# A change to a kernel

A Trainium2 kernel in raw Bass. Each change is traced through the code before it is run; then its result is given, and at the end why.

## The inputs

From the reference program:

~~~python
D_MODEL = 1024
BATCH = 1
SEQ = 256
DEPTH = 2
CHUNK = 64
Q_BLOCK = 128
MLA_HEADS = 8
MLA_Q_LORA = 384
MLA_KV_LORA = 256
MLA_NOPE_DIM = 64
MLA_ROPE_DIM = 32
MLA_V_DIM = 64
ROPE_THETA = 10000.0
SWA_Q_HEADS = 8
SWA_KV_HEADS = 2
SWA_HEAD_DIM = 64
SWA_WINDOW = 128
SWA_WINDOW_CHUNKS = SWA_WINDOW // CHUNK
DENSE_FF = 2816
N_EXPERTS = 8
TOP_K = 2
EXPERT_FF = 3584
N_DENSE = (DEPTH + 1) // 2
N_MOE = DEPTH // 2
N_BRANCHES = 2
RMS_EPS = 1e-6
NEG_INF = -1e30
IN_SIZES = (
    MLA_Q_LORA,
    MLA_KV_LORA,
    MLA_ROPE_DIM,
    SWA_Q_HEADS * SWA_HEAD_DIM,
    SWA_KV_HEADS * SWA_HEAD_DIM,
    SWA_KV_HEADS * SWA_HEAD_DIM,
    N_BRANCHES * D_MODEL,
)
IN_COLS = sum(IN_SIZES)
IN_OFFSETS = [int(v) for v in np.cumsum(IN_SIZES)[:-1]]
kernel_name = "hybrid_mla_swa_sink_moe_streaming"
_drawn_inputs = setup_inputs
def setup_inputs(seed: int = 0) -> dict:
    key = jax.random.key(seed)
    ks = jax.random.split(key, 32)
    f32 = jnp.float32
    def nrm(k, shape, fan_in):
        return jax.random.normal(k, shape, f32) * (fan_in ** -0.5)
    def gain(k, shape):
        return 1.0 + 0.1 * jax.random.normal(k, shape, f32)
    return {
        "x": jax.random.normal(ks[0], (BATCH, SEQ, D_MODEL), f32),
        "g_attn_norm": gain(ks[1], (DEPTH, D_MODEL)),
        "w_in": nrm(ks[2], (DEPTH, D_MODEL, IN_COLS), D_MODEL),
        "b_gate": 0.1 * jax.random.normal(ks[3], (DEPTH, N_BRANCHES * D_MODEL), f32),
        "g_q_norm": gain(ks[4], (DEPTH, MLA_Q_LORA)),
        "w_q_up": nrm(ks[5], (DEPTH, MLA_Q_LORA, MLA_HEADS * (MLA_NOPE_DIM + MLA_ROPE_DIM)), MLA_Q_LORA),
        "g_kv_norm": gain(ks[6], (DEPTH, MLA_KV_LORA)),
        "w_kv_up": nrm(ks[7], (DEPTH, MLA_KV_LORA, MLA_HEADS * (MLA_NOPE_DIM + MLA_V_DIM)), MLA_KV_LORA),
        "sinks": jax.random.normal(ks[8], (DEPTH, SWA_Q_HEADS), f32),
        "w_br_mla": nrm(ks[9], (DEPTH, MLA_HEADS * MLA_V_DIM, D_MODEL), MLA_HEADS * MLA_V_DIM),
        "w_br_swa": nrm(ks[10], (DEPTH, SWA_Q_HEADS * SWA_HEAD_DIM, D_MODEL), SWA_Q_HEADS * SWA_HEAD_DIM),
        "w_out": nrm(ks[11], (DEPTH, D_MODEL, D_MODEL), D_MODEL),
        "g_ffn_norm": gain(ks[12], (DEPTH, D_MODEL)),
        "dense_w_gate": nrm(ks[13], (N_DENSE, D_MODEL, DENSE_FF), D_MODEL),
        "dense_w_up": nrm(ks[14], (N_DENSE, D_MODEL, DENSE_FF), D_MODEL),
        "dense_w_down": nrm(ks[15], (N_DENSE, DENSE_FF, D_MODEL), DENSE_FF),
        "w_router": nrm(ks[16], (N_MOE, D_MODEL, N_EXPERTS), D_MODEL),
        "moe_w_gate": nrm(ks[17], (N_MOE, N_EXPERTS, D_MODEL, EXPERT_FF), D_MODEL),
        "moe_w_up": nrm(ks[18], (N_MOE, N_EXPERTS, D_MODEL, EXPERT_FF), D_MODEL),
        "moe_w_down": nrm(ks[19], (N_MOE, N_EXPERTS, EXPERT_FF, D_MODEL), EXPERT_FF),
        "g_final": gain(ks[20], (D_MODEL,)),
    }
def setup_inputs(seed=0):
    import zlib
    import numpy as np
    out = dict(_drawn_inputs(seed))
    spreads = {}
    factors = {'g_q_norm': 3.485, 'sinks': 2.873}
    for name, (base, spread) in spreads.items():
        noise = np.random.default_rng([zlib.crc32(name.encode()), seed]).standard_normal(out[name].shape)
        drawn = base * np.exp(spread * noise) if base else spread * noise
        out[name] = __import__('jax').numpy.asarray(drawn.astype(out[name].dtype))
    for name, factor in factors.items():
        out[name] = (out[name] * factor).astype(out[name].dtype)
    return out
~~~

## The kernel

This version passes the check below. Parts that the changes do not touch are left out, as marked.

~~~python
from contextlib import ExitStack
import concourse.bass as bass
from concourse import mybir
F32 = mybir.dt.float32
F32R = mybir.dt.float32r
I32 = mybir.dt.int32
ALU = mybir.AluOpType
ACT = mybir.ActivationFunctionType
AX = mybir.AxisListType.X
P = 128
D = 1024
SEQ = 256
NB = SEQ // P
KD = D // P
DEPTH = 2
# ... lines 16 to 21 left out
KQ, KKV = Q_LORA // P, KV_LORA // P
SW_KV, SW_D = 2, 64
FF = 2816
NE = 8
# ... lines 26 to 28 left out
SWA_SCALE = float(SW_D) ** -0.5
# ... lines 30 to 40 left out
S, SE = 3, 4
N = 512
# ... lines 43 to 53 left out
K_IDENT = K_DIST + SEQ
K_BEFORE = K_IDENT + P
K_IOTA = K_BEFORE + P
K_LOWER = K_IOTA + SEQ
K_ROW = K_LOWER + NE * NE
K_KEEP = K_ROW + NB * NE
K_SPARE = K_KEEP + NB * NE
K_ALL = K_SPARE + 2 * NB
SPARE = NE * P
G_LAYER = KD + KQ + KKV + KD
G_ATTN, G_Q, G_KV, G_FFN = 0, KD, KD + KQ, KD + KQ + KKV
# ... lines 65 to 76 left out
def trunk(nc, x, w_in, b_gate, w_q_up, w_kv_up, sinks, w_br_mla, w_br_swa, w_out, dense_w_gate, dense_w_up,
# ... lines 78 to 85 left out
        for c0, n in PROJ:
# ... lines 87 to 121 left out
    UM = len(units)
    assert UM == at[1, "ffn"]
    with ExitStack() as ctx:
        used = [(nc.sbuf_base + 31) // 32 * 32]
        def place(name, shape, dt, offset=None):
            size = 4
            for s in shape[1:]:
                size *= s
            if offset is None:
                offset = used[0]
                used[0] += (size + 31) // 32 * 32
            assert offset + size <= nc.sbuf_usable_end, (name, offset + size)
            return nc.alloc_sbuf_tensor_at(name, shape, dt, offset=offset)
        def sem(name):
            return ctx.enter_context(nc.semaphore(name))
# ... lines 137 to 139 left out
        xs = place("xs", [P, NB, D], F32)
        o_xn = used[0]
        xn = place("xn", [P, NB, D], F32)
# ... lines 143 to 146 left out
        hTh = place("hTh", [P, KD, SEQ], F32R)
        hTl = place("hTl", [P, KD, SEQ], F32R)
# ... lines 149 to 155 left out
        sg = place("sg", [P, 2, N], F32, o_o)
        av = place("av", [P, 2, N], F32, o_o + 4096)
# ... lines 158 to 162 left out
        o_g = used[0]
# ... lines 164 to 167 left out
        heTl = place("heTl", [P, KD, P], F32R, o_g + 4096)
        oe = place("oe", [P, D], F32, o_g + 8192)
        pick = place("pick", [P, NB, P], F32, o_g + 12288)
        cw = place("cw", [P, NB, P], F32, o_g + 13312)
# ... lines 172 to 177 stand in the diff
        o_kT = used[0]
        kT = place("kT", [P, HEADS, SEQ], F32)
        gfin = place("gfin", [P, D], F32, o_kT)
# ... lines 181 to 189 left out
        cst = place("cst", [P, K_ALL], F32)
        gcol = place("gcol", [P, DEPTH * G_LAYER], F32)
        sk = place("sk", [P, DEPTH, HEADS], F32)
        sk_neg = place("sk_neg", [P, DEPTH, HEADS], F32)
        ones = place("ones", [P, P], F32)
        krt = place("krt", [P, 4, NB * HALF], F32)
        st = place("st", [P, 16], F32)
        eps = place("eps", [P, 1], F32)
        nm = place("nm", [P, 2, 4], F32)
        sink_d = place("sink_d", [P, NB, HEADS], F32)
        sink_e = place("sink_e", [P, NB, HEADS], F32)
        sums = place("sums", [P, 2, NB, HEADS], F32)
# ... lines 202 to 210 stand in the diff
        rank = place("rank", [P, NB, NE], F32, o_sx + 1088)
        mask = place("mask", [P, NB, NE], F32, o_sx + 1152)
        lmax = place("lmax", [P, NB], F32, o_sx + 1216)
        pe8 = place("pe8", [P, NB, NE], F32, o_sx + 1248)
        psum8 = place("psum8", [P, NB], F32, o_sx + 1312)
        comb = place("comb", [P, NB, NE], F32, o_sx + 1344)
        pos = place("pos", [P, NB, NE], F32, o_sx + 1408)
        most = place("most", [P, 1], F32, o_sx + 1472)
# ... lines 219 to 228 left out
        A = [ctx.enter_context(nc.psum_tensor(f"A{i}", [P, N], F32)) for i in range(4)]
        T = [ctx.enter_context(nc.psum_tensor(f"T{i}", [P, N], F32)) for i in range(2)]
        DN = [ctx.enter_context(nc.psum_tensor(f"DN{i}", [P, N], F32)) for i in range(2)]
        TB = T + DN
        ident = cst[:, K_IDENT:K_IDENT + P]
        before = cst[:, K_BEFORE:K_BEFORE + P]
        raw_landed = [sem(f"raw_landed{i}") for i in range(R)]
        hi_done = sem("hi_done")
        lo_done = sem("lo_done")
        unit_used = sem("unit_used")
# ... lines 239 to 244 left out
        sink_landed = sem("sink_landed")
        rows_landed = sem("rows_landed")
        sink_negated = sem("sink_negated")
        router_landed = sem("router_landed")
        gfin_landed = sem("gfin_landed")
        bg_landed = [sem(f"bg_landed{i}") for i in range(2)]
        out_landed = sem("out_landed")
        ones_set = sem("ones_set")
        act_own = sem("act_own")
        dve_own = sem("dve_own")
# ... lines 255 to 261 stand in the diff
            return KD * (NORM_AT[n] - 1) + k
        proj_act, proj_dve = layered("proj_act"), layered("proj_dve")
# ... lines 264 to 276 left out
        mg_T, mg_hi, mg_lo = layered("mg_T"), layered("mg_hi"), layered("mg_lo")
        x_added = layered("x_added")
# ... lines 279 to 289 stand in the diff
        zero_set, zero_landed = sem("zero_set"), sem("zero_landed")
        weighed, scattered, he_landed = sem("weighed"), sem("scattered"), sem("he_landed")
        rows_landed_out, weights_known, back_landed = sem("rows_out"), sem("weights_known"), sem("back_landed")
        pool_own = sem("pool_own")
        oe_full, oe_act, oe_dve = sem("oe_full"), sem("oe_act"), sem("oe_dve")
        last_full, last_added, last_squared = sem("last_full"), sem("last_added"), sem("last_squared")
# ... lines 296 to 309 left out
        def split_hi(act, u, e=None):
            n = UNIT if u >= UM else units[u][1] * units[u][2]
            act.wait_ge(raw_landed[u % R], 16 * (u // R + 1) + times(e, 16 * EU // R))
            g = u - UM + times(e, EU) if in_main(u) else None
# ... lines 314 to 320 stand in the diff
        def split_lo(dve, u, e=None):
            n = UNIT if u >= UM else units[u][1] * units[u][2]
            dve.wait_ge(hi_done, u + 1 + times(e, EU))
            hi, lo = split_slot(u, e)
            nc.vector.tensor_tensor(lo[:, :n], raw[:, u % R, :n], hi[:, :n].bitcast(F32), ALU.subtract
                                    ).then_inc(lo_done, 1)
        class Lead:
            def __init__(self, eng, split, first, last, e=None):
                self.eng, self.split, self.next, self.last, self.e = eng, split, first, last, e
            def to(self, u):
                while self.next < min(u, self.last):
                    self.split(self.eng, self.next, self.e)
                    self.next += 1
        def split_tile(u, kk, n, c0=0, width=None, e=None):
            a = kk * n + c0
            b = a + (n if width is None else width)
            hi, lo = split_slot(u, e)
            return hi[:, a:b], lo[:, a:b]
        def product(o, hi, lo, wh, wl, start, stop):
            nc.tensor.matmul(o, hi, wh, start=start, stop=False)
            nc.tensor.matmul(o, hi, wl, start=False, stop=False)
            return nc.tensor.matmul(o, lo, wh, start=False, stop=stop)
# ... lines 343 to 348 left out
        BR = [[A[:2], A[2:]], [DN, T]]
        MB = A[:2] + T
        KV = [A[:2], DN]
        QB = T + A[:2]
        OUT = [DN, A[2:]]
        def turned(j, b):
            return T[b] if j < DG else A[2 + b]
        def down_order(j):
            if j < DG:
                return [(b, h, [DN, T][b][h]) for b in range(NB) for h in range(2)]
# ... lines 359 to 421 left out
        def _(act):
            own = [0]
            def done(ins):
                own[0] += 1
                ins.then_inc(act_own, 1)
                return own[0]
# ... lines 428 to 431 left out
            def root(n):
                for b in range(NB):
                    v = done(nc.scalar.activation(xn[:, b, :], xs[:, b, :], ACT.Square, accum_out=st[:, b:b + 1]))
                act.wait_ge(act_own, v)
                nc.scalar.activation(st[:, 2:4], st[:, 0:2], ACT.Sqrt, scale=1.0 / D, bias=eps[:]
                                     ).then_inc(norm_root, 1)
            def norm_high(n, gains, fills=range(4)):
                for i in fills:
                    act.wait_ge(norm_T, 4 * (NORM_AT[n] - 2) + i + 1)
                    for kk in range(2):
                        k = 2 * i + kk
                        nc.scalar.activation(hTh[:, k, :], TB[i][:, kk * SEQ:(kk + 1) * SEQ], ACT.Copy,
                                             scale=gcol[:, gains + k:gains + k + 1]).then_inc(norm_hi, 1)
# ... lines 445 to 457 left out
            for l in range(DEPTH):
# ... lines 459 to 560 left out
                for f in range(NF):
# ... lines 562 to 570 left out
                    if f == 4:
                        act.wait_ge(gate_added[l], 4)
# ... lines 573 to 581 stand in the diff
                    act.wait_ge(gate_added[l], 6 + 2 * n)
# ... lines 583 to 586 left out
                for i in range(4):
                    lead.to(at[l, "out"] + (1 if i < 2 else 3))
                    act.wait_ge(mg_T[l], i + 1)
# ... lines 590 to 598 stand in the diff
                    u0 = at[0, "ffn"]
                    for j in range(DG + 1):
# ... lines 601 to 603 left out
                        if j < DG:
                            act.wait_ge(unit_used, u + 2)
# ... lines 606 to 610 left out
                        if j:
                            m = min(N, FF - (j - 1) * N)
                            for b in range(NB):
                                q = NB * (j - 1) + b
                                act.wait_ge(ff_T[0], q + 1)
# ... lines 616 to 629 stand in the diff
                for kk in range(4):
                    k = 4 * i + kk
                    c = G_LAYER + G_FFN + k
                    nc.scalar.activation(heTh[:, k, :], T[i][:, kk * P:(kk + 1) * P], ACT.Copy,
                                         scale=gcol[:, c:c + 1]).then_inc(he_hi, 1)
            def expert(base, n, e, following):
# ... lines 636 to 665 left out
                act.wait_ge(unit_used, base + EU + e * EU)
                nc.scalar.activation(oe[:, 0:N], DN[0][:], ACT.Copy).then_inc(oe_act, 1)
# ... lines 668 to 670 left out
            def last_root():
                nc.scalar.activation(st[:, 14:15], eps[:], ACT.Sqrt)
                for b in range(NB):
                    low, high, below = (st[:, 3 * b + i:3 * b + i + 1] for i in range(3))
# ... lines 675 to 690 stand in the diff
            more = act.value_load(flag[0:1, 0:1], min_val=0, max_val=1)
            with act.If(more < 1):
                last_root()
            with act.Else():
                act.wait_ge(unit_used, UM + NE * EU)
# ... lines 696 to 699 left out
                act.wait_ge(x_added[1], X_AGAIN + 4 * NE)
                last_root()
        @block.vector
        def _(dve):
            own = [0]
            def done(ins):
                own[0] += 1
                ins.then_inc(dve_own, 1)
                return own[0]
            def settle():
                dve.wait_ge(dve_own, own[0])
# ... lines 711 to 722 left out
            def invert(n):
                dve.wait_ge(norm_root, NORM_AT[n])
                nc.vector.reciprocal(st[:, 12:14], st[:, 2:4]).then_inc(norm_inv, 1)
                dve.wait_ge(norm_inv, NORM_AT[n])
            def norm_low(n, gains, fills=range(4)):
                for i in fills:
                    dve.wait_ge(norm_hi, split_of(n, 2 * i + 2))
                    for kk in range(2):
                        k = 2 * i + kk
                        nc.vector.scalar_tensor_tensor(
                            hTl[:, k, :], TB[i][:, kk * SEQ:(kk + 1) * SEQ], gcol[:, gains + k:gains + k + 1],
                            hTh[:, k, :].bitcast(F32), ALU.mult, ALU.subtract).then_inc(norm_lo, 1)
            nc.vector.memset(ones[:], 1.0).then_inc(ones_set, 1)
            nc.vector.memset(eps[:], EPS).then_inc(ones_set, 1)
            for l in range(DEPTH):
# ... lines 738 to 884 left out
                def merged_low(half):
                    for i in range(2 * half, 2 * half + 2):
                        lead.to(at[l, "out"] + (1 if i < 2 else 3))
                        dve.wait_ge(mg_hi[l], i + 1)
                        nc.vector.tensor_tensor(hTl[:, 2 * i:2 * i + 2, :],
                                                MB[i][:].rearrange("p (k t) -> p k t", k=2),
                                                hTh[:, 2 * i:2 * i + 2, :].bitcast(F32), ALU.subtract
                                                ).then_inc(mg_lo[l], 1)
                for kind in range(2):
                    for n in range(2):
# ... lines 895 to 903 stand in the diff
                        dve.wait_ge(gate_ready[l], 4 * n + 4)
# ... lines 905 to 909 left out
                        if kind:
                            dve.wait_ge(gated[l], 4 + 2 * (n + 1))
                            for b in range(NB):
# ... lines 913 to 928 stand in the diff
                        u = u0 + group_at(j)
                        lead.to(u + (4 if j < DG else 1))
# ... lines 931 to 950 left out
                        for g in {0: [], DG - 1: [], DG: [DG - 1, DG]}.get(j, [j]):
                            if g == DG:
                                lead.to(at[1, "in"] + 1)
                            for i, (b, h, bank) in enumerate(down_order(g)):
                                if i == 3:
                                    dve.wait_ge(unit_used, u0 + down_at(g - 1, DG) + (2 if g < DG else m // SEQ))
                                else:
                                    dve.wait_ge(down_done, 3 * (g - 1) + i + 1)
                                c = xs[:, b, h * N:(h + 1) * N]
# ... lines 960 to 1010 stand in the diff
                dve.wait_ge(selected, chosen_before + 1)
                for b in range(NB):
                    nc.vector.tensor_scalar(pick[:, b], cst[:, K_IOTA + turn * P:K_IOTA + (turn + 1) * P],
                                            posc[:, b:b + 1], None, ALU.is_equal).then_inc(picked, 1)
            def weigh(turn, col, chosen_before, placed=False):
                if not placed:
                    nc.vector.tensor_copy(posc[:], pos[:, :, bass.ds(col, 1)].rearrange("p b a -> p (b a)")
                                          ).then_inc(selected, 1)
                nc.vector.tensor_copy(combc[:], comb[:, :, bass.ds(col, 1)].rearrange("p b a -> p (b a)")
                                      ).then_inc(selected, 1)
                dve.wait_ge(selected, chosen_before + (1 if placed else 2))
                for b in range(NB):
                    nc.vector.tensor_scalar(cw[:, b], cst[:, K_IOTA + turn * P:K_IOTA + (turn + 1) * P],
                                            posc[:, b:b + 1], combc[:, b:b + 1], ALU.is_equal, ALU.mult
                                            ).then_inc(weighed, 1)
# ... lines 1026 to 1039 left out
            def add_spread(b, banks, full, value, added):
                for h in range(2):
                    dve.wait_ge(full, value + h)
                    c = xs[:, b, h * N:(h + 1) * N]
                    nc.vector.tensor_tensor(c, banks[h][:], c, ALU.add).then_inc(added, 1)
            def expert(base, n, e, following):
                ahead = Lead(dve, split_lo, base, base + EU + (S if following else 0), e)
                ahead.next += S
                for j in range(EG + 1):
                    u = base + group_at(j)
                    ahead.to(u + (5 if j < EG else 2))
                    if j:
# ... lines 1052 to 1059 stand in the diff
                        dve.wait_ge(silu_done[1], EG * n + j + 1 + e * EG)
                        nc.vector.tensor_tensor(av[:, j % 2], A[2 + j % 2][:], sg[:, j % 2], ALU.mult
# ... lines 1062 to 1067 left out
                ahead.to(base + EU + S)
                if n == 0 and e:
# ... lines 1070 to 1079 stand in the diff
                dve.wait_ge(x_added[1], X_AGAIN)
                for b in range(NB):
                    add_spread(b, A[2 * b:], last_full, 2 * b + 1, last_added)
            def last_rows():
                dve.wait_ge(gfin_landed, 16)
                for b in range(NB):
                    dve.wait_ge(norm_root, NORM_AT[4] + b)
                    nc.vector.reciprocal(st[:, 12 + b:13 + b], st[:, 8 + b:9 + b]).then_inc(norm_inv, 1)
                    dve.wait_ge(norm_inv, NORM_AT[4] + b)
                    nc.vector.scalar_tensor_tensor(gout[:, b, :], xs[:, b, :], st[:, 12 + b:13 + b], gfin[:],
                                                   ALU.mult, ALU.mult).then_inc(rows_ready, 1)
            more = dve.value_load(flag[0:1, 0:1], min_val=0, max_val=1)
            with dve.If(more < 1):
                last_adds()
                last_rows()
# ... lines 1095 to 1102 stand in the diff
                    expert(UM + NE * EU, NE, e, False)
                    for b in range(NB):
                        add_spread(b, DN, oe_full, 2 * b + 1 + e * 4, x_added[1])
                dve.wait_ge(x_added[1], X_AGAIN + 4 * NE)
                last_rows()
        @block.tensor
        def _(pe):
            def turn_x(n, x_there, halves):
                for i in range(4):
                    if i % 2 == 0:
                        pe.wait_ge(x_there, halves[i // 2])
                    for kk in range(2):
                        for b in range(NB):
                            k = 2 * i + kk
                            last = nc.tensor.transpose(TB[i][:, (kk * NB + b) * P:(kk * NB + b + 1) * P],
                                                       xs[:, b, k * P:(k + 1) * P], ident)
                    last.then_inc(norm_T, 1)
# ... lines 1120 to 1132 left out
            def stir(count):
                for i in range(count):
                    nc.tensor.matmul(A[3][:, 0:P], ones[:], ones[:], start=True, stop=True)
# ... lines 1136 to 1150 left out
            for l in range(DEPTH):
# ... lines 1152 to 1308 left out
                def projected(n, half):
                    pe.wait_ge(mg_lo[l], 2 * half + 2)
                    columns(at[l, "out"] + 2 * half + n, 4 * half, 4, KD, N, hTh, hTl, OUT[n])
# ... lines 1312 to 1321 left out
                projected(0, 0)
# ... lines 1323 to 1332 stand in the diff
                        n = min(N, FF - j * N)
                        u = u0 + group_at(j)
                        if j < DG:
                            if j:
                                pe.wait_ge(silu_done[0], NB * j)
                            for h in range(2):
                                pe.wait_ge(norm_lo, split_of(2, 4 * (h + 1)))
# ... lines 1340 to 1357 left out
                        if j:
# ... lines 1359 to 1361 left out
                            for r in range(kt // 2):
                                pe.wait_ge(lo_done, ud + r + 1)
                                for i, (b, h, bank) in enumerate(down_order(j)):
                                    for kk in range(2):
                                        k = 2 * r + kk
                                        wh, wl = split_tile(ud + r, kk, D, h * N, N)
                                        last = product(bank[:], aTh[:, b, k, :], aTl[:, b, k, :], wh, wl,
                                                       k == 0, k == kt - 1)
                                    if i == 3:
# ... lines 1371 to 1398 stand in the diff
                    k = 4 * i + kk
                    for b in range(NB):
                        last = nc.tensor.matmul(T[i][:, kk * P:(kk + 1) * P], xn[:, b, k * P:(k + 1) * P],
# ... lines 1402 to 1413 left out
            def expert(base, n, e, following):
                def products(u, h, bank):
                    pe.wait_ge(lo_done, u + 1 + e * EU)
                    for kk in range(4):
                        k = 4 * h + kk
# ... lines 1419 to 1431 stand in the diff
                        pe.wait_ge(ff_ready[1], EG * n + j + e * EG)
# ... lines 1433 to 1436 left out
                        if following and j == EG:
                            pe.wait_ge(he_lo, 8 * n + 12 + e * 8)
# ... lines 1439 to 1456 left out
                    if j:
# ... lines 1458 to 1462 left out
                        for i in range(2):
                            pe.wait_ge(lo_done, ud + i + 1 + e * EU)
                            for kk in range(2):
                                k = 2 * i + kk
                                for h in range(2):
                                    wh, wl = split_tile(ud + i, kk, D, h * N, N, e)
                                    last = product(DN[h][:], aTh[:, q, k, :], aTl[:, q, k, :], wh, wl,
                                                   j == 1 and k == 0, j == EG and k == 3)
                            last.then_inc(unit_used, 1)
# ... lines 1472 to 1479 stand in the diff
            pe.wait_ge(oe_dve, NE)
# ... lines 1481 to 1494 left out
        def _(pool):
# ... lines 1496 to 1508 left out
            def done(ins):
                own[0] += 1
                ins.then_inc(pool_own, 1)
            def settle():
                pool.wait_ge(pool_own, own[0])
# ... lines 1514 to 1529 left out
            for r in range(2):
# ... lines 1531 to 1537 left out
                done(pool.tensor_tensor(row_sum[:], row_sum[:], spare, ALU.add))
                settle()
# ... lines 1540 to 1545 stand in the diff
                                            xn[:, b, :], None).then_inc(scattered, 16)
# ... lines 1547 to 1552 stand in the diff
                of_turn(r, row_out, row_sum[:])
                done(pool.tensor_copy(slot_out[:, r, :], row_sum[:]))
                of_turn(r, kept_comb, back_w[:, r, :])
            pool.sem_inc(weights_known, 1)
# ... lines 1557 to 1632 left out
~~~

## The check

Each version is built for the chip and then run in the instruction-level simulator with its race detector on. The run must end, and the outputs must be finite and agree with the reference within bounds. A version can fail by a data race, a semaphore race, a deadlock, NaN or inf, wrong values, a read of memory that it has not written, or a refusal by the build. The simulator fills memory that was never written with NaN and refuses most reads of bytes that still belong to an earlier tile. The race detector takes semaphore waits and drains, with what follows from them, as order. Queue order serves between TensorE's matmuls and transposes, except in the row-tile case below; on another engine it does not order a compute instruction's write after an earlier compute instruction's read, whatever the distance. It also counts as data races, when nothing orders them, two engines on one PSUM bank and 32-partition quadrant, reads included; two matmuls from different row tiles of one tiling mode into one bank and quadrant; and two Pool instructions in which different Q7 cores both read or both write the same 16 partitions, the cores being counted from each operand's start partition. A wait on an engine's compute instruction covers its earlier compute instructions. Most reads of SBUF or PSUM bytes last written under another tensor's name are refused, padding included.

## Change 1, to the kernel above

~~~diff
--- before.py
+++ after.py
@@ -172,6 +172,7 @@
         cwT = place("cwT", [P, SEQ], F32, o_g + 14336)
         gout = place("gout", [P, NB, D], F32, o_g)
         xT = place("xT", [P, KD + KD * SEQ], F32, o_g)
+        xf = place("xf", [P, 2, NB, 4, P], F32, o_g)
         o_qT = used[0]
         qT = place("qT", [P, HEADS, SEQ], F32)
         back = [place(f"back{b}", [P, 2, D], F32, o) for b, o in enumerate((o_pj, o_qT))]
@@ -202,9 +203,7 @@
         rsum = place("rsum", [P, HEADS], F32)
         on = place("on", [P, N], F32)
         wr = place("wr", [P, KD, NE], F32)
-        wrh = place("wrh", [P, KD, NE], F32R)
-        wrl = place("wrl", [P, KD, NE], F32R)
-        lgT = place("lgT", [P, SEQ], F32, o_kT + 4096)
+        wrg = place("wrg", [P, KD, NE], F32)
         lg = place("lg", [P, NB, NE], F32, o_sx)
         above = place("above", [P, NB, NE, NE], F32, o_sx + 64)
         ties = place("ties", [P, NB, NE, NE], F32, o_sx + 576)
@@ -255,7 +254,7 @@
         def layered(name):
             return [sem(f"{name}{l}") for l in range(DEPTH)]
         norm_root, norm_inv = sem("norm_root"), sem("norm_inv")
-        NORM_AT = {0: 1, 2: 2, 1: 3, 3: 4, 4: 5}
+        NORM_AT = {0: 1, 2: 2, 1: 3, 3: 4, 4: 6}
         rows_ready = sem("rows_ready")
         norm_T, norm_hi, norm_lo = sem("norm_T"), sem("norm_hi"), sem("norm_lo")
         def split_of(n, k):
@@ -279,11 +278,12 @@
         silu_done, ff_ready = layered("silu_done"), layered("ff_ready")
         ff_T, ff_hi, ff_lo = layered("ff_T"), layered("ff_hi"), layered("ff_lo")
         down_done = sem("down_done")
-        wr_hi, wr_lo = sem("wr_hi"), sem("wr_lo")
-        logits_done, logits_out, logits_T = sem("logits_done"), sem("logits_out"), sem("logits_T")
+        wr_gained, half_out = sem("wr_gained"), sem("half_out")
+        turned_out = sem("turned_out")
+        logits_done = sem("logits_done")
         mask_ready, counted = sem("mask_ready"), sem("counted")
         lmax_ready, lexp_done = sem("lmax_ready"), sem("lexp_done")
-        routed, selected = sem("routed"), sem("selected")
+        routed, selected, comb_ready = sem("routed"), sem("selected"), sem("comb_ready")
         picked, gathered = sem("picked"), sem("gathered")
         he_hi, he_lo = sem("he_hi"), sem("he_lo")
         cw_T, cw_out = sem("cw_T"), sem("cw_out")
@@ -314,7 +314,7 @@
             if g is not None and g >= SE:
                 act.wait_ge(unit_used, UM + g - SE + 1)
             elif g == S:
-                act.wait_ge(logits_done, 1)
+                act.wait_ge(unit_used, UM)
             elif u >= S:
                 act.wait_ge(unit_used, u - S + 1 + times(e, EU))
             nc.scalar.activation(split_slot(u, e)[0][:, :n], raw[:, u % R, :n], ACT.Copy).then_inc(hi_done, 1)
@@ -573,9 +573,6 @@
                         bias_chunk(l, 3)
                 lead.to(at[l, "br"] + 3)
                 probs_out(NF - 1)
-                if l == 1:
-                    act.wait_ge(router_landed, 16)
-                    nc.scalar.activation(wrh[:], wr[:], ACT.Copy).then_inc(wr_hi, 1)
                 for n in range(2):
                     if n:
                         o_high(3)
@@ -590,9 +587,9 @@
                     nc.scalar.activation(hTh[:, 2 * i:2 * i + 2, :], MB[i][:].rearrange("p (k t) -> p k t", k=2),
                                          ACT.Copy).then_inc(mg_hi[l], 1)
                 lead.to(at[l, "ffn"] + 2)
-                norm_high(2 + l, l * G_LAYER + G_FFN)
-                root(2 + l)
                 if l == 0:
+                    norm_high(2, G_FFN)
+                    root(2)
                     lead.to(at[0, "ffn"] + 4)
                     act.wait_ge(norm_inv, NORM_AT[2])
                 if l == 0:
@@ -616,14 +613,41 @@
                                 nc.scalar.activation(aTh[:, b, :m // P, :],
                                                      turned(j, b)[:, :m].rearrange("p (k t) -> p k t", t=P),
                                                      ACT.Copy).then_inc(ff_hi[0], 1)
+            def square_half(b, h, x_there, value):
+                act.wait_ge(x_there, value)
+                nc.scalar.activation((sg, av)[h][:, b, :], xs[:, b, h * N:(h + 1) * N], ACT.Square,
+                                     accum_out=st[:, 3 * b + h:3 * b + h + 1]).then_inc(last_squared, 1)
+            def root_of(b, squares):
+                low, high, below = (st[:, 3 * b + i:3 * b + i + 1] for i in range(3))
+                act.wait_ge(last_squared, squares)
+                nc.scalar.activation(below, low, ACT.Identity, scale=1.0 / D, bias=eps[:]).then_inc(last_squared, 1)
+                act.wait_ge(last_squared, squares + 1)
+                nc.scalar.activation(st[:, 8 + b:9 + b], high, ACT.Sqrt, scale=1.0 / D, bias=below
+                                     ).then_inc(norm_root, 1)
+            def turned_rows(h, b):
+                act.wait_ge(norm_T, 4 * (NORM_AT[3] - 2) + 2 * h + b + 1)
+                nc.scalar.activation(xf[:, h, b].rearrange("p k t -> p (k t)"), TB[2 * h + b][:], ACT.Copy
+                                     ).then_inc(turned_out, 1)
+            def scaled_rows(b):
+                act.wait_ge(norm_inv, NORM_AT[3] + b)
+                nc.scalar.activation(xn[:, b, :], xs[:, b, :], ACT.Copy, scale=st[:, 12 + b:13 + b]
+                                     ).then_inc(rows_ready, 1)
             first = Lead(act, split_hi, UM, UM + S)
             first.to(UM + 1)
-            act.wait_ge(logits_done, 1)
-            nc.scalar.activation(lgT[0:NE, :], A[0][0:NE, :SEQ], ACT.Copy).then_inc(logits_out, 1)
-            act.wait_ge(lmax_ready, 1)
+            nc.scalar.activation(st[:, 14:15], eps[:], ACT.Sqrt)
+            first.to(UM + 2)
             for b in range(NB):
-                nc.scalar.activation(pe8[:, b, :], lg[:, b, :], ACT.Exp, bias=lmax[:, b:b + 1]
-                                     ).then_inc(lexp_done, 1)
+                square_half(b, 0, x_added[1], b + 1)
+            for b in range(NB):
+                turned_rows(0, b)
+            square_half(0, 1, x_added[1], 3)
+            turned_rows(1, 0)
+            root_of(0, 3)
+            turned_rows(1, 1)
+            square_half(1, 1, x_added[1], 4)
+            root_of(1, 5)
+            for b in range(NB):
+                scaled_rows(b)
             first.to(UM + S)
             def tokens_high(i, n, e):
                 act.wait_ge(gathered, 2 * n + i + 1 + e * 2)
@@ -675,16 +699,20 @@
                     act.wait_ge(last_added, 2 * b + 1)
                     nc.scalar.activation(xn[:, b, :N], xs[:, b, :N], ACT.Square, accum_out=low
                                          ).then_inc(last_squared, 1)
-                    act.wait_ge(last_squared, 3 * b + 1)
+                    act.wait_ge(last_squared, 6 + 3 * b + 1)
                     nc.scalar.activation(below, low, ACT.Identity, scale=1.0 / D, bias=eps[:]
                                          ).then_inc(last_squared, 1)
                     act.wait_ge(last_added, 2 * b + 2)
                     nc.scalar.activation(xn[:, b, N:], xs[:, b, N:], ACT.Square, accum_out=high
                                          ).then_inc(last_squared, 1)
-                    act.wait_ge(last_squared, 3 * b + 3)
+                    act.wait_ge(last_squared, 6 + 3 * b + 3)
                     nc.scalar.activation(st[:, 8 + b:9 + b], high, ACT.Sqrt, scale=1.0 / D, bias=below
                                          ).then_inc(norm_root, 1)
             head(0, 0)
+            for b in range(NB):
+                act.wait_ge(lmax_ready, 1)
+                nc.scalar.activation(pe8[:, b, :], lg[:, b, :], ACT.Exp, bias=lmax[:, b:b + 1], scale=st[:, 12 + b:13 + b]
+                                     ).then_inc(lexp_done, 1)
             for e in range(NE):
                 expert(UM, 0, e, e < NE - 1)
             act.wait_ge(routed, 1)
@@ -895,9 +923,10 @@
                         if kind == 0 and n == 1:
                             o_low(3)
                         if l == 1 and kind == n == 0:
-                            dve.wait_ge(wr_hi, 1)
-                            nc.vector.tensor_tensor(wrl[:], wr[:], wrh[:].bitcast(F32), ALU.subtract
-                                                    ).then_inc(wr_lo, 1)
+                            dve.wait_ge(router_landed, 16)
+                            c = G_LAYER + G_FFN
+                            nc.vector.tensor_tensor(wrg[:], wr[:], gcol[:, c:c + KD].unsqueeze(2).broadcast_to(
+                                [P, KD, NE]), ALU.mult).then_inc(wr_gained, 1)
                         u = at[l, "br"] + 2 * kind + n
                         lead.to(u + (2 if kind else 3))
                         dve.wait_ge(unit_used, u + 1)
@@ -913,16 +942,22 @@
                                 nc.vector.tensor_tensor(mg[:, b, c], mg[:, b, c], gates[:, 2 + n, b, :], ALU.add
                                                         ).then_inc(merged[l], 1)
                             merged_low(n)
+                first = Lead(dve, split_lo, UM, UM + S)
                 for n in range(2):
                     u = at[l, "out"] + 2 + n
                     lead.to(u + 3)
-                    dve.wait_ge(unit_used, u + 1)
+                    if l:
+                        first.to(UM + n + 1)
                     for b in range(NB):
+                        if l and n and b == 0:
+                            dve.wait_ge(half_out, 1)
+                        else:
+                            dve.wait_ge(unit_used, u + 1)
                         c = xs[:, b, n * N:(n + 1) * N]
                         nc.vector.tensor_tensor(c, OUT[n][b][:], c, ALU.add).then_inc(x_added[l], 1)
-                norm_low(2 + l, l * G_LAYER + G_FFN)
-                invert(2 + l)
                 if l == 0:
+                    norm_low(2, G_FFN)
+                    invert(2)
                     u0 = at[0, "ffn"]
                     for j in range(DG + 1):
                         n = min(N, FF - j * N)
@@ -960,51 +995,59 @@
                                 dve.wait_ge(x_added[0], 4 * g)
                                 nc.vector.tensor_tensor(c, bank[:], c, ALU.add).then_inc(x_added[0], 1)
                     dve.wait_ge(x_added[0], X_DENSE)
+            def invert_block(b):
+                dve.wait_ge(norm_root, NORM_AT[3] + b)
+                nc.vector.reciprocal(st[:, 12 + b:13 + b], st[:, 8 + b:9 + b]).then_inc(norm_inv, 1)
+            lower = cst[:, K_LOWER:K_ROW].rearrange("p (e f) -> p e f", e=NE)
+            def rank_block(b):
+                dve.wait_ge(logits_done, b + 1)
+                done(nc.vector.tensor_copy(lg[:, b], A[b][:, :NE]))
+                settle()
+                other = lg[:, b].unsqueeze(1).broadcast_to([P, NE, NE])
+                this = lg[:, b].unsqueeze(2).broadcast_to([P, NE, NE])
+                done(nc.vector.tensor_tensor(ties[:, b], other, this, ALU.is_equal))
+                done(nc.vector.tensor_tensor(above[:, b], other, this, ALU.is_gt))
+                settle()
+                done(nc.vector.tensor_tensor(ties[:, b], ties[:, b], lower, ALU.mult))
+                settle()
+                done(nc.vector.tensor_tensor(above[:, b], above[:, b], ties[:, b], ALU.add))
+                settle()
+                done(nc.vector.tensor_reduce(rank[:, b], above[:, b], AX, ALU.add))
+                settle()
+                nc.vector.tensor_scalar(mask[:, b], rank[:, b], 2.0, None, ALU.is_lt).then_inc(mask_ready, 1)
+            def first_pick(b):
+                dve.wait_ge(counted, b + 1)
+                done(nc.vector.scalar_tensor_tensor(pos[:, b], A[2][:, b * NE:(b + 1) * NE], 1.0, mask[:, b],
+                                                    ALU.add, ALU.mult))
+                settle()
+                nc.vector.tensor_scalar(pick[:, b], cst[:, K_IOTA + 1:K_IOTA + 1 + P], pos[:, b, 0:1], None,
+                                        ALU.is_equal).then_inc(picked, 1)
+            invert_block(0)
             for b in range(NB):
-                nc.vector.tensor_scalar(xn[:, b, :], xs[:, b, :], st[:, 12 + b:13 + b], None, ALU.mult
-                                        ).then_inc(rows_ready, 1)
-            first = Lead(dve, split_lo, UM, UM + S)
-            first.to(UM + 1)
-            dve.wait_ge(logits_T, 1)
+                rank_block(b)
+            invert_block(1)
+            dve.wait_ge(mask_ready, NB)
             for b in range(NB):
-                done(nc.vector.tensor_scalar(lg[:, b], A[1][:, b * NE:(b + 1) * NE], st[:, 12 + b:13 + b], None,
-                                             ALU.mult))
-            settle()
+                first_pick(b)
             done(nc.vector.tensor_reduce(lmax[:], lg[:], AX, ALU.max))
             settle()
-            nc.vector.tensor_scalar(lmax[:], lmax[:], -1.0, None, ALU.mult).then_inc(lmax_ready, 1)
-            for b in range(NB):
-                other = lg[:, b].unsqueeze(1).broadcast_to([P, NE, NE])
-                this = lg[:, b].unsqueeze(2).broadcast_to([P, NE, NE])
-                done(nc.vector.tensor_tensor(above[:, b], other, this, ALU.is_gt))
-                done(nc.vector.tensor_tensor(ties[:, b], other, this, ALU.is_equal))
-            settle()
-            lower = cst[:, K_LOWER:K_ROW].rearrange("p (e f) -> p e f", e=NE)
-            for b in range(NB):
-                done(nc.vector.tensor_tensor(ties[:, b], ties[:, b], lower, ALU.mult))
-            settle()
-            done(nc.vector.tensor_tensor(above[:], above[:], ties[:], ALU.add))
-            settle()
-            done(nc.vector.tensor_reduce(rank[:], above[:], AX, ALU.add))
-            settle()
-            nc.vector.tensor_scalar(mask[:], rank[:], 2.0, None, ALU.is_lt).then_inc(mask_ready, 1)
-            dve.wait_ge(mask_ready, 1)
-            dve.wait_ge(lexp_done, NB)
-            done(nc.vector.tensor_tensor(pe8[:], pe8[:], mask[:], ALU.mult))
-            settle()
-            done(nc.vector.tensor_reduce(psum8[:], pe8[:], AX, ALU.add))
-            settle()
-            done(nc.vector.reciprocal(psum8[:], psum8[:]))
-            settle()
-            done(nc.vector.tensor_tensor(comb[:], pe8[:], psum8[:].unsqueeze(2).broadcast_to([P, NB, NE]), ALU.mult))
-            dve.wait_ge(counted, 1)
-            cnt = A[2][:, :NB * NE].rearrange("p (b e) -> p b e", b=NB)
-            done(nc.vector.scalar_tensor_tensor(pos[:], cnt, 1.0, mask[:], ALU.add, ALU.mult))
+            done(nc.vector.scalar_tensor_tensor(lmax[:], lmax[:], -1.0, st[:, 12:14], ALU.mult, ALU.mult))
+            done(nc.vector.tensor_scalar(pos[:], pos[:], -1.0, None, ALU.add))
+            dve.wait_ge(counted, NB + 1)
             done(nc.vector.tensor_reduce(most[:], A[2][:, NB * NE:NB * NE + NE], AX, ALU.max))
             settle()
-            done(nc.vector.tensor_scalar(pos[:], pos[:], -1.0, None, ALU.add))
+            nc.vector.sem_inc(lmax_ready, 1)
             nc.vector.tensor_scalar(flag[:], most[:], float(P), None, ALU.is_gt).then_inc(routed, 1)
-            settle()
+            def combine():
+                dve.wait_ge(lexp_done, NB)
+                done(nc.vector.tensor_tensor(pe8[:], pe8[:], mask[:], ALU.mult))
+                settle()
+                done(nc.vector.tensor_reduce(psum8[:], pe8[:], AX, ALU.add))
+                settle()
+                done(nc.vector.reciprocal(psum8[:], psum8[:]))
+                settle()
+                nc.vector.tensor_tensor(comb[:], pe8[:], psum8[:].unsqueeze(2).broadcast_to([P, NB, NE]), ALU.mult
+                                        ).then_inc(comb_ready, 1)
             def choose(turn, col, chosen_before):
                 nc.vector.tensor_copy(posc[:], pos[:, :, bass.ds(col, 1)].rearrange("p b a -> p (b a)")
                                       ).then_inc(selected, 1)
@@ -1052,8 +1095,10 @@
                         dve.wait_ge(ff_hi[1], EG * n + j + e * EG)
                         nc.vector.tensor_tensor(aTl[:, (j - 1) % 2], T[(j - 1) % 2][:].rearrange("p (k t) -> p k t", k=4),
                                                 aTh[:, (j - 1) % 2].bitcast(F32), ALU.subtract).then_inc(ff_lo[1], 1)
+                    if n == 0 and e == 0 and j == 0:
+                        combine()
                     if n == 0 and e == NE - 2 and j == EG - 2:
-                        weigh(0, NE - 1, 1)
+                        weigh(0, NE - 1, 0)
                     if j < EG:
                         ahead.to(u + (7 if j < EG - 1 else 6))
                         dve.wait_ge(unit_used, u + 4 + e * EU)
@@ -1070,10 +1115,9 @@
                     dve.wait_ge(rows_landed_out, 16 * e)
                 dve.wait_ge(unit_used, base + EU + e * EU)
                 nc.vector.tensor_copy(oe[:, N:], DN[1][:]).then_inc(oe_dve, 1)
-            choose(0, 0, 0)
-            first.to(UM + S)
             for i in range(2):
                 tokens_low(i, 0, 0)
+            first.to(UM + S)
             for e in range(NE):
                 expert(UM, 0, e, e < NE - 1)
             def last_adds():
@@ -1095,8 +1139,8 @@
             with dve.Else():
                 last_adds()
                 with dve.Fori(0, NE) as e:
-                    choose(1, e, 3 + e * 2)
-                    weigh(1, e, 4 + e * 2, True)
+                    choose(1, e, 2 + e * 2)
+                    weigh(1, e, 3 + e * 2, True)
                     Lead(dve, split_lo, UM + NE * EU, UM + NE * EU + S, e).to(UM + NE * EU + S)
                     for i in range(2):
                         tokens_low(i, NE, e)
@@ -1323,10 +1367,10 @@
                 turn_merged(1)
                 projected(1, 0)
                 projected(0, 1)
-                projected(1, 1)
-                turn_x(2 + l, x_added[l], (2, 4))
-                pe.wait_ge(norm_lo, split_of(2 + l, 4))
                 if l == 0:
+                    projected(1, 1)
+                    turn_x(2, x_added[0], (2, 4))
+                    pe.wait_ge(norm_lo, split_of(2, 4))
                     u0 = at[0, "ffn"]
                     pe.wait_ge(x_added[0], 4)
                     for j in range(DG + 1):
@@ -1371,28 +1415,49 @@
                                         last.then_inc(unit_used, 1)
                                     elif k == kt - 1:
                                         last.then_inc(down_done, 1)
-            pe.wait_ge(norm_lo, split_of(3, KD))
-            pe.wait_ge(wr_lo, 1)
-            for k in range(KD):
-                last = product(A[0][0:NE, :SEQ], wrh[:, k, :], wrl[:, k, :], hTh[:, k, :], hTl[:, k, :],
-                               k == 0, k == KD - 1)
-            last.then_inc(logits_done, 1)
-            stir(6)
-            pe.wait_ge(logits_out, 1)
+            def last_projected(b, kks):
+                for kk in kks:
+                    wh, wl = split_tile(UM - 1, kk, N)
+                    last = product(OUT[1][b][:], hTh[:, 4 + kk, b * P:(b + 1) * P], hTl[:, 4 + kk, b * P:(b + 1) * P],
+                                   wh, wl, False, kk == 3)
+                return last
+            def turn_rows(h, b):
+                for kk in range(4):
+                    k = 4 * h + kk
+                    last = nc.tensor.transpose(TB[2 * h + b][:, kk * P:(kk + 1) * P], xs[:, b, k * P:(k + 1) * P], ident)
+                last.then_inc(norm_T, 1)
+            def logits(h, b):
+                pe.wait_ge(turned_out, 2 * h + b + 1)
+                for kk in range(4):
+                    k = 4 * h + kk
+                    last = nc.tensor.matmul(A[b][:, :NE], xf[:, h, b, kk], wrg[:, k], start=k == 0, stop=k == KD - 1)
+                if h:
+                    last.then_inc(logits_done, 1)
+            pe.wait_ge(lo_done, UM)
+            last_projected(0, range(4)).then_inc(half_out, 1)
+            pe.wait_ge(x_added[1], 2)
             for b in range(NB):
-                last = nc.tensor.transpose(A[1][:, b * NE:(b + 1) * NE], lgT[0:NE, b * P:(b + 1) * P],
-                                           ident[0:NE, 0:NE])
-            last.then_inc(logits_T, 1)
-            stir(16)
+                turn_rows(0, b)
+            last_projected(1, range(2))
+            pe.wait_ge(x_added[1], 3)
+            turn_rows(1, 0)
+            last_projected(1, range(2, 4)).then_inc(unit_used, 1)
+            pe.wait_ge(wr_gained, 1)
+            logits(0, 0)
+            logits(1, 0)
+            pe.wait_ge(x_added[1], 4)
+            turn_rows(1, 1)
+            logits(0, 1)
+            logits(1, 1)
             pe.wait_ge(mask_ready, 1)
-            nc.tensor.matmul(A[2][:, 0:NE], before, mask[:, 0, :], start=True, stop=True)
-            nc.tensor.matmul(A[2][:, NE:2 * NE], ones[:], mask[:, 0, :], start=True, stop=False)
-            nc.tensor.matmul(A[2][:, NE:2 * NE], before, mask[:, 1, :], start=False, stop=True)
-            nc.tensor.matmul(A[2][:, 2 * NE:3 * NE], ones[:], mask[:, 0, :], start=True, stop=False)
-            nc.tensor.matmul(A[2][:, 2 * NE:3 * NE], ones[:], mask[:, 1, :], start=False, stop=True
-                             ).then_inc(counted, 1)
-            stir(6)
-            pe.wait_ge(routed, 1)
+            c0, c1, call = (A[2][:, i * NE:(i + 1) * NE] for i in range(3))
+            nc.tensor.matmul(c0, before, mask[:, 0, :], start=True, stop=True).then_inc(counted, 1)
+            stir(4)
+            nc.tensor.matmul(c1, ones[:], mask[:, 0, :], start=True, stop=False)
+            pe.wait_ge(mask_ready, 2)
+            nc.tensor.matmul(c1, before, mask[:, 1, :], start=False, stop=True).then_inc(counted, 1)
+            nc.tensor.matmul(call, ones[:], mask[:, 0, :], start=True, stop=False)
+            nc.tensor.matmul(call, ones[:], mask[:, 1, :], start=False, stop=True).then_inc(counted, 1)
             def gather(i, n, e):
                 pe.wait_ge(picked, 2 * spreads(n, e))
                 for kk in range(4):
@@ -1419,13 +1484,14 @@
                         wh, wl = split_tile(u, kk, N, e=e)
                         last = product(bank[:], heTh[:, k, :], heTl[:, k, :], wh, wl, k == 0, k == KD - 1)
                     last.then_inc(unit_used, 1)
-                pe.wait_ge(he_lo, 8 * n + 8 + e * 8)
                 for j in range(EG + 1):
                     u = base + group_at(j)
                     if j < EG:
                         if j >= 2:
                             pe.wait_ge(silu_done[1], EG * n + j - 1 + e * EG)
                         for h in range(2):
+                            if j == 0:
+                                pe.wait_ge(he_lo, 8 * n + 4 * h + 4 + e * 8)
                             products(u + h, h, A[j % 2])
                     if j:
                         q = (j - 1) % 2
@@ -1472,8 +1538,9 @@
             def head(n, e):
                 for i in range(2):
                     gather(i, n, e)
+            for b in range(NB):
+                pe.wait_ge(rows_ready, b + 1)
             head(0, 0)
-            stir(6)
             for e in range(NE):
                 expert(UM, 0, e, e < NE - 1)
             pe.wait_ge(oe_act, NE)
@@ -1540,6 +1607,7 @@
                 done(pool.tensor_copy(slot_in[:, r, :], row_sum[:]))
                 settle()
             pool.wait_ge(zero_landed, 16)
+            pool.wait_ge(rows_ready, NB)
             for r in range(2):
                 for b in range(NB):
                     pool.indirect_dma_start(by_slot, bass.IndirectOffsetOnAxis(ap=slot_in[:, r, b:b + 1], axis=0),
@@ -1547,6 +1615,7 @@
             done(pool.tensor_tensor(kept[:], fit[:], table(K_KEEP), ALU.mult))
             settle()
             done(pool.tensor_tensor(row_out[:], row[:], kept[:], ALU.mult))
+            pool.wait_ge(comb_ready, 1)
             done(pool.tensor_tensor(kept_comb[:], comb[:], kept[:], ALU.mult))
             settle()
             for r in range(2):
~~~

### Trace

1. Hunks in order.
- `xf` placed at `o_g`: 2·2·4·128·4 = 8192 bytes, the span of `heTh` and `heTl`.
- `wrh`, `wrl`, `lgT` go; `wrg` F32 arrives.
- `NORM_AT[4]` becomes 6.
- New semaphores: `wr_gained`, `half_out`, `turned_out`, `comb_ready`.
- `split_hi` for g == S waits `unit_used` UM.
- ACT: `wrh` copy removed; `norm_high`/`root` for layer 0 only; half squares into `sg`/`av`, copies into `xf`, `scaled_rows` into `xn`; `last_root` offsets raised by 6; Exp gets a scale.
- DVE: `wrg` product; residual adds use `half_out`; per-block `rank_block` and `first_pick` on A[0], A[1], A[2]; `combine` moved into expert 0; `selected` counts lowered by one.
- PE: `last_projected` on A[2], A[3]; `turn_rows` on T and DN; `logits` on A[0], A[1]; counts on A[2] with three `counted` increments; `he_lo` waited per half; `rows_ready` waited.
- Pool: waits for `rows_ready` and `comb_ready`.

2. Does `xf` collide with its neighbours at `o_g`? It ends at `o_g + 8192`, where `oe` begins. The logits matmuls are its readers. `tokens_high` overwrites `heTh` after `act.wait_ge(gathered, ...)`, and `gather` comes later on PE than every `logits`; matmuls complete in program order. `heTl` is written by `tokens_low`, whose body is left out; the printed PE wait on `he_lo` precedes its reads. `xf` is written whole, per (h, b), before `turned_out` allows that read.

3. Do the square counts agree? ACT issues square (0,0), (1,0), (0,1), giving `last_squared` 3. `root_of(0, 3)` waits 3, its Identity makes 4, and it waits 4. Square (1,1) makes 5; `root_of(1, 5)` waits 5, then 6. `last_root` starts from 6: 7, 8, 9 for b=0, matching `6 + 3 * b + 1` and `6 + 3 * b + 3`; b=1 waits 10 and 12. Roots make `norm_root` 4 and 5, and `NORM_AT[4]` = 6 continues with 6 and 7. `st` columns are 0,1,2 for b=0 and 3,4,5 for b=1. These counts agree.

4. Could the new order deadlock? PE fills `half_out`, then waits `x_added[1]` 2, which DVE supplies from `unit_used` UM−1 after `projected(0, 1)`. DVE's `first.to(UM + 1)` and `first.to(UM + 2)` need `hi_done` for two expert units; ACT's splits need `unit_used` UM−2 and UM−1, both before that point. ACT's third split needs UM, and sits behind `scaled_rows`, by which time `last_projected(1, range(2, 4))` has incremented it. `norm_T` runs 9, 10, 11, 12 for rows (0,0), (0,1), (1,0), (1,1), and `turned_rows` waits 8 + 2h + b + 1, the same order. `turned_out` values 1, 3, 2, 4 are asked for by `logits` as (0,0), (1,0), (0,1), (1,1), all reached. DVE's `rank_block(0)` needs `logits_done` 1 and `invert_block(0)` needs `norm_root` 4; ACT reaches that root with no DVE dependence beyond `x_added` 3. No cycle shows.

5. PSUM during the half projections. `OUT[1]` is A[2], A[3]. DVE adds A[2] after `half_out` 1 while PE continues in A[3]: different banks. `turn_rows(0, b)` uses T, whose last readers are covered by `mg_lo` 4 in `projected(0, 1)`. `turn_rows(1, b)` uses DN, read by the first two adds, covered by `x_added[1]` 2. `logits` uses A[0] and A[1], covered by the same `mg_lo` wait. DVE reads A[0] after `logits_done` 1 while PE is in A[1]. `stir(4)` writes A[3], after PE's `pe.wait_ge(x_added[1], 4)`, so the DVE read of A[3] is over.

6. The counts bank. All three count groups lie in one bank: `c0, c1, call = (A[2][:, i * NE:(i + 1) * NE] for i in range(3))`, columns 0–7, 8–15, 16–23, on all 128 partitions. PE issues:
- wait `mask_ready` 1, `c0`, `counted` 1;
- `stir(4)` on A[3];
- `c1` with `start=True`, no wait before it;
- wait `mask_ready` 2, `c1` again, `counted` 2;
- two `call` matmuls, the last making `counted` 3.
DVE issues, after its own `mask_ready` 2 and `invert_block(1)`, `first_pick(0)`: `dve.wait_ge(counted, b + 1)` with b=0, so 1, then `scalar_tensor_tensor(pos[:, b], A[2][:, b * NE:(b + 1) * NE], ...)`.
What keeps PE out of A[2] during that read? The increment at `counted` 1 covers only `c0`. The four matmuls on `c1` and `call` follow it on PE, and none waits for anything DVE does after this read; the only DVE event PE waits for is `mask_ready` 2, which DVE raises before the read. So the second `c1` matmul and both `call` matmuls are unordered against DVE's read of columns 0–7, as is the first `c1` matmul. The columns are disjoint, but the Trainium skill's page "PSUM — Partial Sum Buffer" says a TensorE write and a VectorE read collide on one bank and quadrant even at disjoint columns.

7. `first_pick(1)` repeats it: it waits `counted` 2 and reads columns 8–15 while `call` may still be written. Only the `most` reduction waits `counted` NB + 1 = 3, after which PE's next A[2] write is in the experts. Does timing hide the pair? After `mask_ready` 2 both engines run at once: PE has short matmuls, DVE has two waits, a reciprocal, then the read. No semaphore separates them whatever the durations, and the check takes only waits and drains as order.

8. Remaining DVE data order. `lmax` uses `st[:, 12:14]`; the reciprocal of block 1 precedes the `done` in `first_pick`, whose `settle` covers earlier instructions. `pos` is decremented after `pick` has read it: the `settle` after the `lmax` reduction covers those reads. `K_IOTA + 1` gives 1 to 128 against the undecremented `pos`; a masked-out 0 never matches. Exp of `lg`·inv − max·inv is the softmax numerator, and the inverse is positive, so ranking unscaled logits is unchanged. Folding the gain into `wrg` is algebraically the same.

9. `combine`, `xn`, Pool. ACT makes `lexp_done` 2 after `head(0, 0)`, needing `lmax_ready` 1, which DVE raises before `tokens_low`. `combine` runs at e=0, j=0, and `comb_ready` precedes Pool's read of `comb`. `xn` is written by ACT, then PE's gather and Pool's scatter wait for `rows_ready` 2. `selected` now starts at 0: `weigh(0, NE - 1, 0)` waits 2, then `choose(1, e, 2 + e*2)` waits 3 and `weigh` waits 4 at e=0. These agree.

10. Weighing. Arithmetic, counts and progress hold on the printed lines, with some slot layouts and `tokens_low` left out. The fault is step 6: PE writes into A[2] and DVE's reads of A[2] at `counted` 1 and 2 have no order on any schedule, and they share bank and quadrants. The forecast is that the race detector reports a PSUM bank conflict there.

Verdict before the run: it fails with a data race (chance of passing: 6 in 100).

### Result

The version failed with a data race.

~~~text
PsumBankConflict: PSUM bank conflict (core 0): DVE READ(A2) and the earlier PE WRITE(A2) both use PSUM bank 2, partitions 0-31, and nothing orders them: the earlier instruction is PE instruction #2578 and engine DVE is only synchronized with PE instructions through #2570.
Prior Instruction I-8937 :  PE Matmult out=[dt.float32@A2_set+16:[[512, 128], [1, 8]]] in=[dt.float32@mask_114_set+8:[[16, 128], [1, 8]], dt.float32@ones_98_set:[[128, 128], [1, 128]]] start_tensor_calc=False stop_tensor_calc=True tile_size=(128, 128) tile_position=(0, 0)  update:S[counted]++1
Current Instruction I-4592 : DVE TensorScalarPtr wait:S[counted]>=1 out=[dt.float32@pos_119_set:[[16, 128], [1, 8]]] in=[dt.float32@A2_set:[[512, 128], [1, 8]], 1, dt.float32@mask_114_set:[[16, 128], [1, 8]]] op0=AluOpType.add reverse0=False op1=AluOpType.mult reverse1=False apply_transpose=False is_tensor_scalar_addr=False is_scalar_tensor_tensor=True is_tensor_tensor_scan=False negate_second_output=False  update:S[dve_own]++1
~~~

## Trying a fix

Step 6 found this fault. PE #2578 (A2+16, `counted` 3) is the last `call` matmul, eight matmuls after `c0`, #2570, which `counted` 1 covers; the DVE read is `first_pick(0)`. One wait for `NB + 1` before either read also cures step 7's `first_pick(1)`.

~~~diff
--- before.py
+++ after.py
@@ -1017,5 +1017,5 @@
                 nc.vector.tensor_scalar(mask[:, b], rank[:, b], 2.0, None, ALU.is_lt).then_inc(mask_ready, 1)
             def first_pick(b):
-                dve.wait_ge(counted, b + 1)
+                dve.wait_ge(counted, NB + 1)
                 done(nc.vector.scalar_tensor_tensor(pos[:, b], A[2][:, b * NE:(b + 1) * NE], 1.0, mask[:, b],
                                                     ALU.add, ALU.mult))
~~~

Both reads of A[2] now follow all count matmuls. PE reaches `counted` 3 after `mask_ready` 2, which DVE raises before `first_pick`, so no cycle arises. PE's later A[2] writes in the experts follow `he_lo`, behind these reads and the `most` reduction. No count or space changes. The remaining risk is a second fault in code that the stopped run had not reached, such as the moved `combine` or the left-out `tokens_low`. Chance of passing: 76 in 100.

The patched version passed the check.

The run confirms that waiting for `counted` 3 ends the reported conflict and shows no other; the patched version was not run on a chip. The patch cures the fault. It gives up the start of the picks at `counted` 1 and 2: no wait for either value remains, and the later wait before `most` is redundant. That the experts' writes follow `he_lo` "behind these reads" rests on the left-out body of `tokens_low`.

## Why change 1 failed

The rule is the check's, and the message states it: two engines on one PSUM bank and quadrant need an order. The PSUM page of the Trainium skill gives the chip's side: a TensorE write against a VectorE read collides even at disjoint columns, raises error 1004 and mostly returns wrong read data. A chip would be harmed when the two overlap in time; that is not run. Before change 1 `counted` was incremented once, on the last count matmul, so its wait covered them all.

The trace in hindsight. The forecast was right, and step 6 decided it.

Step 7 miscounts: "DVE has two waits, a reciprocal, then the read". After `mask_ready` 2 is raised there are three: `norm_root` 5, `mask_ready` 2 and `counted` 1. The conclusion does not depend on it.

Step 7's second pair, `first_pick(1)` against `call`, is real by the printed lines and was not reported; the same wait in the patched version orders it too.

Step 8's iota start and step 2's `heTh` place rest on left-out lines. The patched version leaves the semaphore increments, `xf`, the iota start and `selected` of steps 2, 3, 4, 8 and 9 as they were, and its pass shows that the check finds no fault there; it does not show where `heTh` lies.

To carry over. When one completion increment over several matmuls is split so that a reader starts earlier, list every later matmul into the same PSUM bank and quadrant: disjoint columns do not protect the early read, so a wait must order the early read against those matmuls, or they must write a different bank or quadrant.
